# A change to a kernel

A Trainium2 kernel in Tile for eight cores. Each change is traced through the code before it is run; then its result is given, and at the end why.

## The inputs

From the reference program:

~~~python
D_MODEL = 1024
BATCH = 1
SEQ = 2048
DEPTH = 1
CHUNK = 64
A_LEFT_CHUNKS = 8
A_BAND = (A_LEFT_CHUNKS + 1) * CHUNK
HEAD_DIM = 64
MIX_WIDTH = D_MODEL
A_HEADS = 8
A_WIDTH = A_HEADS * HEAD_DIM
B_HEADS = 4
B_WIDTH = B_HEADS * 2 * HEAD_DIM
A_MAX_REL = 128
A_REL_SIZE = 2 * A_MAX_REL + 1
T5_BUCKETS = 32
T5_MAX_DIST = 128
D_FF = 2816
CONV_WIDTH = 3
Q_BLOCK = 128
RMS_EPS = 1e-6
IN_COLS = 3 * A_WIDTH + 3 * B_WIDTH
kernel_name = "hybrid_chunked_diff_convffn_trunk"
_drawn_inputs = setup_float32
def setup_float32(seed: int = 0) -> dict:
    key = jax.random.key(0)
    ks = jax.random.split(key, 20)
    f32 = jnp.float32
    nrm = lambda k, shape, scale: (jax.random.normal(k, shape, f32) * scale)
    return {
        "x": nrm(ks[0], (BATCH, SEQ, D_MODEL), 1.0),
        "attn_norm_g": 1.0 + nrm(ks[1], (DEPTH, D_MODEL), 0.02),
        "w_in": nrm(ks[2], (DEPTH, D_MODEL, IN_COLS), D_MODEL ** -0.5),
        "a_rel_bias": nrm(ks[3], (DEPTH, A_HEADS, A_REL_SIZE), 0.2),
        "t5_bias": nrm(ks[4], (T5_BUCKETS, 2 * B_HEADS), 0.2),
        "lambda_q1": nrm(ks[5], (DEPTH, HEAD_DIM), 0.1),
        "lambda_k1": nrm(ks[6], (DEPTH, HEAD_DIM), 0.1),
        "lambda_q2": nrm(ks[7], (DEPTH, HEAD_DIM), 0.1),
        "lambda_k2": nrm(ks[8], (DEPTH, HEAD_DIM), 0.1),
        "subln_g": 1.0 + nrm(ks[9], (DEPTH, 2 * HEAD_DIM), 0.02),
        "w_out": nrm(ks[10], (DEPTH, MIX_WIDTH, D_MODEL), MIX_WIDTH ** -0.5),
        "ffn_norm_g": 1.0 + nrm(ks[11], (DEPTH, D_MODEL), 0.02),
        "w_up": nrm(ks[12], (DEPTH, D_MODEL, 2 * D_FF), D_MODEL ** -0.5),
        "conv_w": nrm(ks[13], (DEPTH, CONV_WIDTH, 2 * D_FF), CONV_WIDTH ** -0.5),
        "conv_b": nrm(ks[14], (DEPTH, 2 * D_FF), 0.02),
        "w_down": nrm(ks[15], (DEPTH, D_FF, D_MODEL), D_FF ** -0.5),
        "final_norm_g": 1.0 + nrm(ks[16], (D_MODEL,), 0.02),
    }
def setup_float32(seed=0):
    import zlib
    import numpy as np
    out = dict(_drawn_inputs(seed))
    spreads = {}
    factors = {'a_rel_bias': 6.279,
     'lambda_q1': 8.0,
     'lambda_k2': 2.745,
     'subln_g': 4.618,
     'ffn_norm_g': 4.076,
     'conv_b': 4.297,
     'final_norm_g': 2.86}
    for name, (base, spread) in spreads.items():
        noise = np.random.default_rng([zlib.crc32(name.encode()), seed]).standard_normal(out[name].shape)
        drawn = base * np.exp(spread * noise) if base else spread * noise
        out[name] = __import__('jax').numpy.asarray(drawn.astype(out[name].dtype))
    for name, factor in factors.items():
        out[name] = (out[name] * factor).astype(out[name].dtype)
    return out
def setup_inputs():
    return {k: jnp.asarray(v).astype(jnp.bfloat16) for k, v in setup_float32(0).items()}
~~~

## The kernel

This version passes the check below.

~~~python
import numpy as np
import concourse.bass as bass
from concourse import mybir
from concourse.masks import make_identity
from contextlib import ExitStack
BF = mybir.dt.bfloat16
F32 = mybir.dt.float32
I32 = mybir.dt.int32
AF = mybir.ActivationFunctionType
OP = mybir.AluOpType
AX = mybir.AxisListType
CORES = ("core_a", "core_b", "hbm")
GROUPS = [list(range(8))]
S, D, DFF = 2048, 1024, 2816
NT = S // 128
EPS = 1e-6
STARTS = [(-90, 14), (-63, 13), (-45, 12), (-31, 11), (-22, 10), (-15, 9), (-11, 8), (-7, 7), (-6, 6), (-5, 5), (-4, 4), (-3, 3), (-2, 2), (-1, 1), (0, 0), (1, 17), (2, 18), (3, 19), (4, 20), (5, 21), (6, 22), (7, 23), (8, 24), (12, 25), (16, 26), (23, 27), (32, 28), (46, 29), (64, 30), (91, 31)]
N1 = 12
ND = 12
NORM2_MAX = 400.0
BIAS_MAX = 20.0
def t5_bucket_of_rel(rel):
    b = 15
    for lo, bb in STARTS:
        if rel >= lo:
            b = bb
    return b
def input_shard_spec():
    return {
        "a_rel_bias": (None, CORES, None),
        "t5_bias": (None, CORES),
    }
def kernel(tc, ins, outs):
    nc = tc.nc
    out = outs[0]
    x = ins["x"][0]
    pid = nc.partition_id()
    onehot_np = np.zeros((32, 384), np.float32)
    for j in range(383):
        onehot_np[t5_bucket_of_rel(127 - j), j] = 1.0
    onehot_np[15, 383] = 1.0
    onehot_d = nc.inline_tensor(onehot_np, name="t5_onehot")
    par_np = np.zeros((8, 2), np.float32)
    for c in range(8):
        par_np[c, c % 2] = 1.0
    par_d = nc.inline_tensor(par_np, name="parity")
    with ExitStack() as top:
        top.enter_context(tc.manual_schedule())
        const = top.enter_context(tc.sbuf_pool(name="const", bufs=1))
        wpool = top.enter_context(tc.sbuf_pool(name="wpool", bufs=1))
        dram = top.enter_context(tc.tile_pool(name="dram", bufs=1, space=bass.MemoryType.DRAM))
        wup1 = wpool.tile([128, 8, 2, N1 * 128], BF, name="wup1")
        wupv = ins["w_up"][0].rearrange("(k p) (h c) -> k p h c", p=128, h=2)
        ident = const.tile([128, 128], BF, name="ident")
        identf = const.tile([128, 128], F32, name="identf")
        ones_bf = const.tile([128, 128], BF, name="ones_bf")
        onesf = const.tile([1, 128], F32, name="onesf")
        eps_t = const.tile([128, 1], F32, name="eps_t")
        colv = const.tile([128, 2, 128], F32, name="colv")
        gat = const.tile([128, 8], F32, name="gat")
        gfin = const.tile([128, D], BF, name="gfin")
        neglam = const.tile([128, 1], F32, name="neglam")
        par = const.tile([128, 2], F32, name="par")
        x2T = const.tile([128, 8, 2, 130], BF, name="x2T")
        h2T = const.tile([128, 8, 2, 130], BF, name="h2T")
        mhalf = const.tile([128, 4], F32, name="mhalf")
        nc.vector.memset(mhalf[:], -0.5)
        zcol = const.tile([128, 1], F32, name="zcol")
        att = ExitStack()
        ap_ = att.enter_context(tc.sbuf_pool(name="ap", bufs=1))
        wout = ap_.tile([128, 8, D], BF, name="wout")
        xown = ap_.tile([128, 8, 2, 130], BF, name="xown")
        OT = [ap_.tile([128, 8, 2, 130], BF, name=f"OT{h}") for h in range(2)]
        Oin = [ap_.tile([128, 8, 2, 130], BF, name=f"Oin{h}", tag="Oin", bufs=1) for h in range(1)]
        qs = ExitStack()
        qp = qs.enter_context(tc.sbuf_pool(name="qp", bufs=1))
        QT = qp.tile([128, S], BF, name="QT")
        KT = qp.tile([128, 2, S], BF, name="KT")
        V = qp.tile([128, NT, 194], BF, name="V")
        Est = qp.tile([128, 2, 256], BF, name="Est")
        n4 = qp.tile([128, NT, 4], F32, name="n4")
        bchk = qp.tile([128, 1], F32, name="bchk")
        sc = [qp.tile([128, 1], F32, name=f"sc{g}") for g in range(4)]
        pr = ExitStack()
        xp = pr.enter_context(tc.sbuf_pool(name="xp", bufs=1, side="right"))
        pss = ExitStack()
        ps = pss.enter_context(tc.psum_pool(name="ps", bufs=1))
        xT = xp.tile([128, 8, 2064], BF, name="xT")
        win = xp.tile([128, 8, 448], BF, name="win")
        rstd = xp.tile([128, NT], F32, name="rstd")
        ss = xp.tile([128, NT], F32, name="ss")
        sv = xp.tile([128, 2, 128], BF, name="sv")
        sva = xp.tile([8, 128], BF, name="sva")
        rows = xp.tile([128, 2, 384], BF, name="rows")
        rows_d = dram.tile([2, 128, 384], BF, name="rows_d")
        wk = pr.enter_context(tc.sbuf_pool(name="wk", bufs=2, side="right"))
        oh = wk.tile([32, 384], F32, name="oh", bufs=1)
        nc.sync.dma_start(out=oh[:], in_=onehot_d[:])
        t5s = wk.tile([32, 1], BF, name="t5s", bufs=1)
        nc.sync.dma_start(out=t5s[:], in_=ins["t5_bias"][:, :])
        rel = wk.tile([128, 257], BF, name="rel", bufs=1)
        nc.sync.dma_start(out=rel[:], in_=ins["a_rel_bias"][0].to_broadcast([128, 257]))
        nc.scalar.preload_act_table_set("natural_log_exp_and_others")
        w3 = ins["w_in"][0].rearrange("(k p) (s c) -> p k s c", p=128, c=512)
        wv = win[:, :, 0:384].rearrange("p k (s h c) -> p k s h c", s=3, h=2)
        nc.scalar.dma_start(out=win[:, :, 320:448], in_=w3[:, :, 5, bass.ds((pid // 2) * 128, 128)])
        for s_ in range(3):
            nc.scalar.dma_start(out=wv[:, :, s_, 0, :], in_=w3[:, :, s_, bass.ds(pid * 64, 64)])
        for s_ in range(2):
            nc.scalar.dma_start(out=wv[:, :, s_, 1, :], in_=w3[:, :, 3 + s_, bass.ds(pid * 64, 64)])
        bounds = [0, 256, 512, 1024, 1536, 2048]
        for a_, b_ in zip(bounds, bounds[1:]):
            nc.sync.dma_start_transpose(xT[:, :, 16 + a_ : 16 + b_], x[a_:b_, :])
        nc.gpsimd.dma_start(out=sva[:], in_=ins["attn_norm_g"][0].rearrange("(t p) -> t p", p=128))
        make_identity(nc, ident[:])
        nc.vector.tensor_copy(identf[:], ident[:])
        nc.vector.memset(ones_bf[:], 1.0)
        nc.vector.memset(onesf[:], 1.0)
        nc.vector.memset(eps_t[:], EPS)
        nc.vector.memset(xT[:, :, 0:16], 0.0)
        nc.vector.memset(V[:, :, 0:1], 1.0)
        nc.vector.memset(V[:, :, 193:194], 1.0)
        nc.vector.memset(sv[:], 0.0)
        nc.vector.memset(OT[0][:, 0, :, 0:2], 0.0)
        nc.vector.memset(KT[64:128, 0, :], 0.0)
        nc.vector.memset(KT[0:64, 1, :], 0.0)
        nc.sync.dma_start(out=par[:], in_=par_d[bass.ds(pid, 1), :].to_broadcast([128, 2]))
        nc.sync.dma_start(out=sv[0:44, 0, :], in_=ins["conv_w"][0, 0].rearrange("(t p) -> t p", p=128))
        nc.sync.dma_start(out=sv[44:88, 0, :], in_=ins["conv_w"][0, 1].rearrange("(t p) -> t p", p=128))
        nc.sync.dma_start(out=sv[0:44, 1, :], in_=ins["conv_w"][0, 2].rearrange("(t p) -> t p", p=128))
        nc.sync.dma_start(out=sv[44:88, 1, :], in_=ins["conv_b"][0].rearrange("(t p) -> t p", p=128))
        nc.sync.dma_start(out=sv[96:104, 0, :], in_=ins["ffn_norm_g"][0].rearrange("(t p) -> t p", p=128))
        nc.sync.dma_start(out=sv[104:105, 0, :], in_=ins["subln_g"][0:1, :])
        lv = wk.tile([128, 4, 64], BF, name="lv", bufs=1)
        for i, nme in enumerate(("lambda_q1", "lambda_k1", "lambda_q2", "lambda_k2")):
            nc.sync.dma_start(out=lv[:, i, :], in_=ins[nme][0:1, :].to_broadcast([128, 64]))
        nc.sync.dma_start(out=wout[:], in_=ins["w_out"][0].rearrange("(k p) c -> p k c", p=128))
        nc.sync.dma_start(out=gfin[:], in_=ins["final_norm_g"][:].rearrange("(o n) -> o n", o=1).to_broadcast([128, D]))
        for k in range(8):
            nc.sync.dma_start(out=wup1[:, k], in_=wupv[k, :, :, 0 : N1 * 128])
        pga = ps.tile([128, 8], BF, name="pga", tag="w", bufs=5)
        nc.tensor.transpose(pga[:], sva[:], ident[0:8, 0:8])
        nc.vector.tensor_copy(gat[:], pga[:])
        def bias_strips():
            t5f = wk.tile([32, 128], F32, name="t5f", bufs=1)
            nc.vector.tensor_copy(t5f[:], t5s[:].to_broadcast([32, 128]))
            pw = ps.tile([128, 384], F32, name="pw", tag="w", bufs=5)
            nc.tensor.matmul(pw[:], lhsT=t5f[:], rhs=oh[:], start=True, stop=True)
            bd = wk.tile([128, 2, 384], F32, name="bd", bufs=1)
            far = wk.tile([128, 2], F32, name="far", bufs=1)
            nc.vector.tensor_copy(far[:, 0:1], rel[:, 256:257])
            nc.vector.tensor_copy(far[:, 1:2], pw[:, 383:384])
            nc.vector.memset(bd[:, 0, :], 0.0)
            nc.vector.tensor_scalar(bd[:, 0, 0:256], rel[:, 1:257], far[:, 0:1], None, op0=OP.subtract)
            nc.vector.tensor_scalar(bd[:, 1, :], pw[:], far[:, 1:2], None, op0=OP.subtract)
            bmx = wk.tile([128, 1], F32, name="bmx", bufs=1)
            bmn = wk.tile([128, 1], F32, name="bmn", bufs=1)
            bdf = bd[:].rearrange("p a b -> p (a b)")
            nc.vector.tensor_reduce(bmx[:], bdf, axis=AX.X, op=OP.max)
            nc.vector.tensor_reduce(bmn[:], bdf, axis=AX.X, op=OP.min)
            nc.vector.scalar_tensor_tensor(bchk[:], bmn[:], -1.0, bmx[:], op0=OP.mult, op1=OP.max)
            nc.vector.tensor_scalar(bchk[:], bchk[:], NORM2_MAX / BIAS_MAX, None, op0=OP.mult)
            nc.vector.tensor_scalar(bd[:], bd[:], BIAS_MAX, None, op0=OP.min)
            nc.scalar.activation(rows[:], bd[:], AF.Exp)
            nc.gpsimd.dma_start(out=rows_d[:].rearrange("a p b -> p a b"), in_=rows[:])
            for a in range(2):
                base = rows_d[a, :, 127:383]
                src = bass.AP(base.tensor, base.offset, [[383, 128], [1, 256]])
                nc.gpsimd.dma_start(out=Est[:, a, :], in_=src)
        def scale_win():
            for k in range(8):
                nc.vector.tensor_scalar(win[:, k, :], win[:, k, :], gat[:, k : k + 1], None, op0=OP.mult)
        def squares(p):
            xs = xT[:, :, 16 + p * 256 : 16 + (p + 1) * 256]
            xq = wk.tile([128, 8, 256], BF, name="xq", tag="xq", bufs=2)
            nc.scalar.activation(xq[:, 0:3, :], xs[:, 0:3, :], AF.Square)
            nc.vector.tensor_tensor(xq[:, 3:8, :], xs[:, 3:8, :], xs[:, 3:8, :], op=OP.mult)
            return xq
        def rms(p, xq):
            pr_ = ps.tile([128, 2], F32, name="pr", tag="w", bufs=5)
            for j in range(2):
                for k in range(8):
                    nc.tensor.matmul(
                        pr_[:, j : j + 1], lhsT=xq[:, k, j * 128 : (j + 1) * 128], rhs=ones_bf[:, 0:1],
                        start=j == 0 and k == 0, stop=k == 7, skip_group_check=True,
                    )
            sl = slice(p * 2, p * 2 + 2)
            nc.vector.tensor_scalar(ss[:, sl], pr_[:], 1.0 / D, EPS, op0=OP.mult, op1=OP.add)
            nc.gpsimd.tensor_tensor(rstd[:, sl], ss[:, sl], mhalf[:, 0:2], op=OP.pow)
        def proj_mm(t):
            pp = ps.tile([128, 448], F32, name="pp", tag="w", bufs=5)
            for k in range(8):
                nc.tensor.matmul(
                    pp[:], lhsT=xT[:, k, 16 + t * 128 : 16 + (t + 1) * 128], rhs=win[:, k, :],
                    start=k == 0, stop=k == 7,
                )
            qk = wk.tile([128, 256], BF, name="qk", tag="qk", bufs=3)
            nc.vector.tensor_scalar(qk[:], pp[:, 0:256], rstd[:, t : t + 1], None, op0=OP.mult)
            nc.scalar.activation(V[:, t, 1:193], pp[:, 256:448], AF.Copy, scale=rstd[:, t : t + 1])
            return qk
        def proj_tr(t, qk):
            pqk = ps.tile([128, 2, 128], BF, name="pqk", tag="w", bufs=5)
            for h in range(2):
                nc.tensor.transpose(pqk[:, h, :], qk[:, h * 128 : (h + 1) * 128], ident[:])
            cs = slice(t * 128, (t + 1) * 128)
            nc.vector.tensor_copy(QT[:, cs], pqk[:, 0, :])
            nc.vector.tensor_copy(KT[0:64, 0, cs], pqk[0:64, 1, :])
            nc.scalar.copy(KT[64:128, 1, cs], pqk[64:128, 1, :])
            qq = wk.tile([128, 256], F32, name="qq", tag="qq", bufs=2)
            nc.gpsimd.tensor_tensor(qq[:], qk[:], qk[:], op=OP.mult)
            return qq
        def norms(t, qq):
            nc.vector.reduce_sum(n4[:, t, :], qq[:].rearrange("p (a b) -> p a b", a=4), axis=AX.X)
        def guard(g):
            mx = wk.tile([128, 1], F32, name="mx", tag="mx", bufs=2)
            m1 = wk.tile([1, 1], F32, name="m1", tag="m1", bufs=2)
            def a():
                nc.vector.tensor_reduce(
                    mx[:], n4[:, 0 : 4 * g + 4, :].rearrange("p a b -> p (a b)"), axis=AX.X, op=OP.max
                )
                nc.vector.tensor_tensor(mx[:], mx[:], bchk[:], op=OP.max)
            def b():
                pm = ps.tile([1, 128], F32, name="pm", tag="w", bufs=5)
                nc.tensor.matmul(pm[:], lhsT=mx[:], rhs=identf[:], start=True, stop=True)
                nc.vector.tensor_reduce(m1[:], pm[:], axis=AX.X, op=OP.max)
                nc.vector.tensor_scalar(m1[:], m1[:], NORM2_MAX, 0.125, op0=OP.is_le, op1=OP.mult)
            def c():
                pm = ps.tile([128, 1], F32, name="pm2", tag="w", bufs=5)
                nc.tensor.matmul(pm[:], lhsT=onesf[:], rhs=m1[:], start=True, stop=True)
                nc.vector.tensor_copy(sc[g][:], pm[:])
            return a, b, c
        pps = qs.enter_context(tc.sbuf_pool(name="pps", bufs=8))
        def attention(g):
            acc = {}
            strips = [("A", kt, max(kt, 4 * g), min(kt + 4, 4 * g + 3)) for kt in range(max(0, 4 * g - 4), 4 * g + 4)]
            near = []
            for s_ in strips:
                near.append(s_)
                near.append(("B", s_[1], max(s_[1], 4 * g), 4 * g + 3))
            far = [("B", kt, 4 * g, 4 * g + 3) for kt in range(4 * g - 4)]
            diag, near = near[-8:], near[:-8]
            wide = far + near
            strips = []
            while diag or wide:
                if wide:
                    strips.append(wide.pop(0))
                if diag:
                    strips.append(diag.pop(0))
            last = {}
            for which, kt, t0, t1 in strips:
                for t in range(t0, t1 + 1):
                    last[which, t] = kt
            started = set()
            live = {}
            def score(n):
                which, kt, t0, t1 = strips[n]
                nq = (t1 - t0 + 1) * 128
                a = 0 if which == "A" else 1
                st = ps.tile([128, 512], F32, name="st", tag="w", bufs=5)
                nc.tensor.matmul(
                    st[:, :nq], lhsT=KT[:, a, kt * 128 : (kt + 1) * 128],
                    rhs=QT[:, t0 * 128 : (t1 + 1) * 128], start=True, stop=True,
                )
                pt = pps.tile([128, 512], BF, name="ptile", tag="ptile")
                nc.scalar.activation(pt[:, :nq], st[:, :nq], AF.Exp, scale=sc[g][:])
                e0, e1 = max(t0, kt), min(t1, kt + 1)
                if e0 <= e1:
                    cs = slice((e0 - t0) * 128, (e1 - t0 + 1) * 128)
                    es = slice((e0 - kt) * 128, (e1 - kt + 1) * 128)
                    nc.vector.tensor_tensor(pt[:, cs], pt[:, cs], Est[:, a, es], op=OP.mult)
                if which == "A" and t1 == kt + 4:
                    c0 = (t1 - t0) * 128 + 64
                    nc.gpsimd.memset(pt[0:64, c0 : c0 + 64], 0.0)
                live[n] = pt
            def value(n):
                if not acc:
                    acc["A"] = ps.tile([128, 4, 65], F32, name="accA", tag="accA", bufs=1)
                    for i in range(2):
                        acc[i] = ps.tile([128, 2, 129], F32, name=f"accB{i}", tag=f"accB{i}", bufs=1)
                which, kt, t0, t1 = strips[n]
                pt = live.pop(n)
                for t in range(t0, t1 + 1):
                    blk = pt[:, (t - t0) * 128 : (t - t0 + 1) * 128]
                    i = t - 4 * g
                    if which == "A":
                        bank, dst, rhs = "A", acc["A"][:, i, :], V[:, kt, 0:65]
                    else:
                        bank, dst, rhs = i // 2, acc[i // 2][:, i % 2, :], V[:, kt, 65:194]
                    nc.tensor.matmul(
                        dst, lhsT=blk, rhs=rhs, start=bank not in started, stop=kt == last[which, t], skip_group_check=True
                    )
                    started.add(bank)
            ons = []
            def normalise():
                rb_ = pps.tile([128, 4, 1], F32, name="rcb", tag="rcb", bufs=2)
                r0 = pps.tile([128, 4, 1], F32, name="rc0", tag="rc0", bufs=2)
                ra = pps.tile([128, 4, 2], F32, name="rca", tag="rca", bufs=2)
                On = pps.tile([128, 4, 256], BF, name="On", tag="On", bufs=2)
                for b in range(2):
                    nc.vector.reciprocal(rb_[:, 2 * b : 2 * b + 2, :], acc[b][:, :, 128:129])
                nc.vector.reciprocal(r0[:], acc["A"][:, :, 0:1])
                for b in range(2):
                    nc.vector.tensor_tensor(
                        On[:, 2 * b : 2 * b + 2, 128:256], acc[b][:, :, 0:128],
                        rb_[:, 2 * b : 2 * b + 2, :].to_broadcast([128, 2, 128]), op=OP.mult,
                    )
                nc.vector.tensor_tensor(
                    ra[:], r0[:].to_broadcast([128, 4, 2]), par[:].unsqueeze(1).to_broadcast([128, 4, 2]), op=OP.mult
                )
                for q in range(2):
                    nc.vector.tensor_tensor(
                        On[:, :, q * 64 : (q + 1) * 64], acc["A"][:, :, 1:65],
                        ra[:, :, q : q + 1].to_broadcast([128, 4, 64]), op=OP.mult,
                    )
                ons.append(On)
            fin = [lambda: finish_tiles(ons[0][:, 0:2], 4 * g), lambda: finish_tiles(ons[0][:, 2:4], 4 * g + 2)]
            return [(lambda n=n: score(n), lambda n=n: value(n)) for n in range(len(strips))], normalise, fin
        def finish_tiles(On, t0):
            h, s0 = t0 // 8, t0 % 8
            pO = ps.tile([128, 2, 2, 128], BF, name="pO", tag="w", bufs=5)
            for j in range(2):
                for a in range(2):
                    nc.tensor.transpose(pO[:, j, a, :], On[:, j, a * 128 : (a + 1) * 128], ident[:])
            nc.vector.tensor_copy(OT[h][:, s0, :, 2:130], pO[:, 0])
            nc.scalar.copy(OT[h][:, s0 + 1, :, 2:130], pO[:, 1])
            for j in range(2):
                s1, h1 = s0 + 1 + j, h
                if s1 == 8:
                    s1, h1 = 0, h + 1
                if h1 < 2:
                    nc.gpsimd.tensor_copy(OT[h1][:, s1, :, 0:2], OT[h][:, s0 + j, :, 128:130])
        def send(h):
            oin = Oin[0] if h == 0 else ap_.tile([128, 8, 2, 130], BF, name="Oin1", tag="Oin", bufs=1)
            with tc.collective(replica_groups=GROUPS, shared_outs=[oin[:]], sems=1) as cc:
                inc = cc.remote_dma_broadcast_einops(
                    oin[:].rearrange("p r a q -> p r (a q)"), OT[h][:].rearrange("p r a q -> p r (a q)"),
                    remote_sem=cc.sems[0], rearrange="R p S f -> S p R f",
                )
                cc.wait_inc(cc.sems[0], inc, acquire=[oin[:]])
            return oin
        def mix_units(h, oin, mp, ps, wtag, wbufs):
            mixT = mp.tile([128, 8, 130], BF, name="mixT", tag="mixT")
            ov = oin[:].rearrange("p (q two) a c -> p q two a c", two=2)
            diff = mp.tile([128, 4, 130], F32, name="diff", tag="diff")
            sq = mp.tile([128, 4, 130], BF, name="sq", tag="sq")
            rs = mp.tile([128, 4, 130], F32, name="rs", tag="rs")
            sq2 = mp.tile([128, 8, 130], BF, name="sq2", tag="sq2")
            r2 = mp.tile([128, 130], F32, name="r2", tag="r2")
            def u0():
                nc.vector.scalar_tensor_tensor(
                    diff[:], ov[:, :, 1, 1, :], neglam[:], ov[:, :, 0, 1, :], op0=OP.mult, op1=OP.add
                )
                nc.scalar.activation(sq[:], diff[:], AF.Square)
                nc.vector.tensor_tensor(mixT[:, 0:4, :], ov[:, :, 0, 0, :], ov[:, :, 1, 0, :], op=OP.add)
            def u1(q):
                pS = ps.tile([128, 260], F32, name="pS", tag=wtag, bufs=wbufs)
                nc.tensor.matmul(
                    pS[:], lhsT=ones_bf[:], rhs=sq[:, 2 * q : 2 * q + 2, :].rearrange("p a b -> p (a b)"), start=True, stop=True
                )
                rq = rs[:, 2 * q : 2 * q + 2, :].rearrange("p a b -> p (a b)")
                nc.scalar.activation(rq, pS[:], AF.Ln, scale=1.0 / 128, bias=eps_t[:])
                nc.scalar.activation(rq, rq, AF.Exp, scale=-0.5)
                nc.vector.tensor_tensor(
                    mixT[:, 4 + 2 * q : 6 + 2 * q, :], diff[:, 2 * q : 2 * q + 2, :], rs[:, 2 * q : 2 * q + 2, :], op=OP.mult
                )
            def u2(m0):
                m1 = min(8, m0 + 3)
                px = ps.tile([128, 3, 130], F32, name="px", tag=wtag, bufs=wbufs)
                for m in range(m0, m1):
                    for k in range(8):
                        nc.tensor.matmul(
                            px[:, m - m0, :], lhsT=wout[:, k, m * 128 : (m + 1) * 128], rhs=mixT[:, k, :],
                            start=m == m0 and k == 0, stop=k == 7, skip_group_check=True,
                        )
                nc.vector.tensor_tensor(x2T[:, m0:m1, h, :], px[:, : m1 - m0, :], xown[:, m0:m1, h, :], op=OP.add)
                nc.scalar.activation(sq2[:, m0:m1, :], x2T[:, m0:m1, h, :], AF.Square)
            def u3():
                pst = ps.tile([128, 130], F32, name="pst", tag=wtag, bufs=wbufs)
                for m in range(8):
                    nc.tensor.matmul(pst[:], lhsT=ones_bf[:], rhs=sq2[:, m, :], start=m == 0, stop=m == 7)
                nc.scalar.activation(r2[:], pst[:], AF.Ln, scale=1.0 / D, bias=eps_t[:])
                nc.scalar.activation(r2[:], r2[:], AF.Exp, scale=-0.5)
            def u4():
                for m in range(8):
                    nc.vector.scalar_tensor_tensor(
                        h2T[:, m, h, :], x2T[:, m, h, :], colv[:, 0, 96 + m : 97 + m], r2[:], op0=OP.mult, op1=OP.mult
                    )
            return [u0, lambda: u1(0), lambda: u1(1), lambda: u2(0), lambda: u2(3), lambda: u2(6), u3, u4]
        def small_consts():
            for j in range(2):
                pt = ps.tile([128, 128], BF, name="ptv", tag="w", bufs=5)
                nc.tensor.transpose(pt[:], sv[:, j, :], ident[:])
                nc.vector.tensor_copy(colv[:, j, :], pt[:])
            lp = wk.tile([128, 2, 64], F32, name="lp", bufs=1)
            nc.vector.tensor_tensor(lp[:, 0, :], lv[:, 0, :], lv[:, 1, :], op=OP.mult)
            nc.vector.tensor_tensor(lp[:, 1, :], lv[:, 2, :], lv[:, 3, :], op=OP.mult)
            ls = wk.tile([128, 2], F32, name="ls", bufs=1)
            nc.vector.reduce_sum(ls[:], lp[:], axis=AX.X)
            le = wk.tile([128, 2], F32, name="le", bufs=1)
            nc.scalar.activation(le[:], ls[:], AF.Exp)
            nc.vector.tensor_scalar(neglam[:], le[:, 1:2], le[:, 0:1], -0.2, op0=OP.subtract, op1=OP.add)
        def scale_wout():
            nc.vector.tensor_scalar(
                wout[:, 4:8, :], wout[:, 4:8, :], colv[:, 0, 104:105], 0.8, op0=OP.mult, op1=OP.mult
            )
        def run(pairs, fill, ahead=3):
            n, done = len(pairs), 0
            for i in range(min(ahead, n)):
                pairs[i][0]()
            for i in range(n):
                if i + ahead < n:
                    pairs[i + ahead][0]()
                pairs[i][1]()
                upto = (i + 1) * len(fill) // n
                while done < upto:
                    fill[done]()
                    done += 1
        qks, qqs, xqs = {}, {}, {}
        def P(t):
            qks[t] = proj_mm(t)
        def T(t):
            qqs[t] = proj_tr(t, qks.pop(t))
        def N(t):
            norms(t, qqs.pop(t))
        def Q(p):
            xqs[p] = squares(p)
        def R(p):
            rms(p, xqs.pop(p))
        bias_strips()
        Q(0)
        scale_win()
        R(0)
        P(0)
        Q(1)
        P(1)
        T(0)
        R(1)
        P(2)
        T(1)
        N(0)
        P(3)
        T(2)
        N(1)
        Q(2)
        Q(3)
        R(2)
        P(4)
        T(3)
        N(2)
        R(3)
        N(3)
        ga, gb, gc = guard(0)
        ga()
        P(5)
        gb()
        T(4)
        gc()
        for a in range(2):
            nc.vector.memset(Est[64:128, a, 0:64], 0.0)
        N(4)
        p0, norm0, fin0 = attention(0)
        run(p0, [lambda: P(6), lambda: T(5), lambda: (Q(4), N(5)), lambda: P(7), lambda: (T(6), R(4))])
        norm0()
        P(8)
        N(6)
        T(7)
        N(7)
        ga, gb, gc = guard(1)
        ga()
        P(9)
        gb()
        fin0[0]()
        fin0[1]()
        gc()
        Q(5)
        T(8)
        R(5)
        p1, norm1, fin1 = attention(1)
        g2, g3 = guard(2), guard(3)
        run(p1, [
            lambda: P(10), lambda: (T(9), Q(6)), lambda: (N(8), N(9)),
            lambda: P(11), lambda: (T(10), R(6)), lambda: (N(10), Q(7)),
            lambda: P(12), lambda: (T(11), R(7)), lambda: N(11),
            lambda: P(13), lambda: (T(12), g2[0]()), lambda: N(12), lambda: (T(13), g2[1]()),
            lambda: (N(13), g2[2]()),
        ])
        p2, norm2, fin2 = attention(2)
        p3, norm3, fin3 = attention(3)
        norm1()
        P(14)
        for i in range(3):
            p2[i][0]()
        fin1[0]()
        fin1[1]()
        oin0 = send(0)
        P(15)
        T(14)
        for h in range(2):
            nc.gpsimd.tensor_copy(xown[:, :, h, :], xT[:, :, bass.ds(pid * 128 + (h * 1024 + 14), 130)])
        mu = mix_units(0, oin0, ap_, ps, "w", 5)
        fill = [lambda: N(14), lambda: T(15), small_consts, lambda: N(15), g3[0], g3[1], g3[2], scale_wout, mu[0], mu[1], mu[2]]
        run([(lambda: None, v) if i < 3 else (s_, v) for i, (s_, v) in enumerate(p2)], fill)
        for i in range(3):
            p3[i][0]()
        norm2()
        mu[3]()
        mu[4]()
        fin2[0]()
        fin2[1]()
        run([(lambda: None, v) if i < 3 else (s_, v) for i, (s_, v) in enumerate(p3)], mu[5:])
        norm3()
        for f in fin3:
            f()
        oin1 = send(1)
        pr.close()
        w2p = top.enter_context(tc.sbuf_pool(name="w2p", bufs=1, side="right"))
        wup2 = w2p.tile([128, 8, 2, (22 - N1) * 128], BF, name="wup2")
        for k in range(8):
            nc.sync.dma_start(out=wup2[:, k], in_=wupv[k, :, :, N1 * 128 :])
        pss.close()
        qs.close()
        ff = top.enter_context(ExitStack())
        fp = ff.enter_context(tc.sbuf_pool(name="fp", bufs=1, side="right"))
        ps = ff.enter_context(tc.psum_pool(name="psf", bufs=1, reuse_waits="tile"))
        def residual(j, tag):
            po = [ps.tile([128, 512], F32, name=f"po{j}{h}", tag=tag, bufs=2) for h in range(2)]
            for h in range(2):
                for m in range(4):
                    nc.tensor.matmul(
                        po[h][:, m * 128 : (m + 1) * 128], lhsT=x2T[:, h * 4 + m, j, 2:130],
                        rhs=ident[:], start=m == 0, stop=False, skip_group_check=True,
                    )
            return po
        def up(js, i):
            wsrc, il = (wup1, i) if i < N1 else (wup2, i - N1)
            n = len(js)
            pus, t0s, t1s, t2s = [], [], [], []
            for half in range(2):
                pu = ps.tile([128, 2, 130], F32, name="pu", tag="pu", bufs=4)
                for k in range(8):
                    nc.tensor.matmul(
                        pu[:, 0:n, :], lhsT=wsrc[:, k, half, il * 128 : (il + 1) * 128],
                        rhs=h2T[:, k, js[0] : js[0] + n, :], start=k == 0, stop=k == 7,
                    )
                pus.append(pu)
            shape = [128, n, 128]
            for half in range(2):
                c = i + 22 * half
                t0 = fp.tile(shape, F32, name="t0", tag=f"t0{n}", bufs=4 - n)
                nc.scalar.activation(
                    t0[:], pus[half][:, 0:n, 2:130], AF.Identity, scale=colv[:, 1, c : c + 1], bias=colv[:, 1, 44 + c : 45 + c]
                )
                t0s.append(t0)
            for half in range(2):
                c = i + 22 * half
                t1 = fp.tile(shape, F32, name="t1", tag=f"t1{n}", bufs=4 - n)
                nc.vector.scalar_tensor_tensor(
                    t1[:], pus[half][:, 0:n, 1:129], colv[:, 0, 44 + c : 45 + c], t0s[half][:], op0=OP.mult, op1=OP.add
                )
                t1s.append(t1)
            for half in range(2):
                c = i + 22 * half
                t2 = fp.tile(shape, F32, name="t2", tag=f"t2{n}", bufs=2 * ND if n == 1 else 4)
                nc.vector.scalar_tensor_tensor(
                    t2[:], pus[half][:, 0:n, 0:128], colv[:, 0, c : c + 1], t1s[half][:], op0=OP.mult, op1=OP.add
                )
                t2s.append(t2)
            return t2s
        def gate(uv, n, eng):
            sg = fp.tile([128, n, 128], F32, name="sg", tag=f"sg{n}", bufs=4 - n)
            nc.scalar.activation(sg[:], uv[0][:], AF.Silu)
            a = fp.tile([128, n, 128], BF, name="actT", tag=f"actT{n}", bufs=2 * ND if n == 1 else 22 - ND)
            eng.tensor_tensor(a[:], sg[:], uv[1][:], op=OP.mult)
            return a
        def down(po, i, a, j):
            for h in range(2):
                nc.tensor.matmul(
                    po[h][:], lhsT=a[:, j, :], rhs=wd[:, i, h * 512 : (h + 1) * 512],
                    start=False, stop=False, skip_group_check=True,
                )
        def final(j, po):
            ssf = fp.tile([128, 2], F32, name="ssf", tag="ssf", bufs=2)
            for h in range(2):
                jk = fp.tile([128, 512], BF, name="jk", tag="jk", bufs=2)
                nc.scalar.activation(jk[:], po[h][:], AF.Square, scale=1.0 / 32, accum_out=ssf[:, h : h + 1])
            st_ = fp.tile([128, 1], F32, name="st_", tag="st_", bufs=2)
            nc.vector.tensor_tensor(st_[:], ssf[:, 0:1], ssf[:, 1:2], op=OP.add)
            rf = fp.tile([128, 1], F32, name="rf", tag="rf", bufs=2)
            nc.gpsimd.tensor_scalar(rf[:], st_[:], EPS, None, op0=OP.add)
            nc.gpsimd.tensor_tensor(rf[:], rf[:], mhalf[:, 0:1], op=OP.pow)
            y = fp.tile([128, D], BF, name="y", tag="y", bufs=2)
            for h in range(2):
                nc.vector.scalar_tensor_tensor(
                    y[:, h * 512 : (h + 1) * 512], po[h][:], rf[:], gfin[:, h * 512 : (h + 1) * 512], op0=OP.mult, op1=OP.mult
                )
            return y
        def ship(j, y):
            with tc.collective(replica_groups=GROUPS, shared_outs=[recv[:]], sems=1) as cc:
                inc = cc.remote_dma_broadcast_einops(recv[:], y[:], remote_sem=cc.sems[0], repeat="R p f -> S p R f")
                cc.wait_inc(cc.sems[0], inc, acquire=[recv[:]])
            ov = out[0][j * 1024 : (j + 1) * 1024, :].rearrange("(r p) c -> p r c", p=128)
            for q in range(2):
                nc.sync.dma_start(out=ov[:, 4 * q : 4 * q + 4, :], in_=recv[:, 4 * q : 4 * q + 4, :])
        mu = mix_units(1, oin1, ap_, ps, "pj", 2)
        uvs = []
        for i in range(ND):
            uvs.append(up([0], i))
            if i >= ND - len(mu):
                mu[i - (ND - len(mu))]()
        att.close()
        wdp = ff.enter_context(tc.sbuf_pool(name="wdp", bufs=1))
        wd = wdp.tile([128, 22, D], BF, name="wd")
        for a, b in ((0, 4), (4, 8), (8, 13), (13, 18), (18, 22)):
            nc.sync.dma_start(
                out=wd[:, a:b, :], in_=ins["w_down"][0][a * 128 : b * 128, :].rearrange("(k p) c -> p k c", p=128)
            )
        recv = wdp.tile([128, 8, D], BF, name="recv")
        acts0, acts1 = {}, {}
        prev = None
        for i in range(ND, 22):
            uv = up([0, 1], i)
            for _ in range(2):
                if len(acts0) < ND:
                    j = len(acts0)
                    acts0[j] = gate(uvs[j], 1, nc.gpsimd)
            if prev is not None:
                acts1[i - 1] = gate(prev, 2, nc.gpsimd)
            prev = uv
        acts1[21] = gate(prev, 2, nc.gpsimd)
        po0 = residual(0, "po")
        po1 = residual(1, "pj")
        def down0(i):
            if i < ND:
                down(po0, i, acts0[i], 0)
            else:
                down(po0, i, acts1[i], 0)
        def down1(i):
            down(po1, i, acts1[i], 0 if i < ND else 1)
        d0 = list(range(22))
        d1 = list(range(ND, 22)) + list(range(ND))
        prev = None
        for i in range(ND):
            uv = up([1], i)
            if prev is not None:
                acts1[i - 1] = gate(prev, 1, nc.gpsimd if i < 8 else nc.vector)
            prev = uv
            if d0:
                for j in d0[:3]:
                    down0(j)
                d0 = d0[3:]
                if not d0:
                    y0 = final(0, po0)
                    ship(0, y0)
            else:
                for j in d1[:2]:
                    down1(j)
                d1 = d1[2:]
        acts1[ND - 1] = gate(prev, 1, nc.vector)
        for j in d1:
            down1(j)
        y1 = final(1, po1)
        ship(1, y1)
~~~

## The check

Each version is built for the chip and then run in the instruction-level simulator with its race detector on. The run must end, and the outputs must be finite and agree with the reference within bounds. A version can fail by a data race, a semaphore race, a deadlock, NaN or inf, wrong values, a read of memory that it has not written, or a refusal by the build. The simulator fills memory that was never written with NaN and refuses most reads of bytes that still belong to an earlier tile. Tile gives a tile its slot at its first write; tiles of one tag take their slots in the order in which the code first writes them, while other ready work may be reordered; a deadlock over slots is found when the kernel is built.

## Change 1, to the kernel above

~~~diff
--- before.py
+++ after.py
@@ -8,6 +8,7 @@
 I32 = mybir.dt.int32
 AF = mybir.ActivationFunctionType
 OP = mybir.AluOpType
+ET = mybir.EngineType
 AX = mybir.AxisListType
 CORES = ("core_a", "core_b", "hbm")
 GROUPS = [list(range(8))]
@@ -81,6 +82,7 @@
         n4 = qp.tile([128, NT, 4], F32, name="n4")
         bchk = qp.tile([128, 1], F32, name="bchk")
         sc = [qp.tile([128, 1], F32, name=f"sc{g}") for g in range(4)]
+        flag = [qp.tile([1, 1], I32, name=f"flag{h}") for h in range(2)]
         pr = ExitStack()
         xp = pr.enter_context(tc.sbuf_pool(name="xp", bufs=1, side="right"))
         pss = ExitStack()
@@ -93,6 +95,7 @@
         sva = xp.tile([8, 128], BF, name="sva")
         rows = xp.tile([128, 2, 384], BF, name="rows")
         rows_d = dram.tile([2, 128, 384], BF, name="rows_d")
+        badd_d = dram.tile([2, 128, 384], F32, name="badd_d")
         wk = pr.enter_context(tc.sbuf_pool(name="wk", bufs=2, side="right"))
         oh = wk.tile([32, 384], F32, name="oh", bufs=1)
         nc.sync.dma_start(out=oh[:], in_=onehot_d[:])
@@ -160,8 +163,10 @@
             nc.vector.tensor_reduce(bmn[:], bdf, axis=AX.X, op=OP.min)
             nc.vector.scalar_tensor_tensor(bchk[:], bmn[:], -1.0, bmx[:], op0=OP.mult, op1=OP.max)
             nc.vector.tensor_scalar(bchk[:], bchk[:], NORM2_MAX / BIAS_MAX, None, op0=OP.mult)
-            nc.vector.tensor_scalar(bd[:], bd[:], BIAS_MAX, None, op0=OP.min)
-            nc.scalar.activation(rows[:], bd[:], AF.Exp)
+            nc.sync.dma_start(out=badd_d[:].rearrange("a p b -> p a b"), in_=bd[:])
+            bdc = wk.tile([128, 2, 384], F32, name="bdc", bufs=1)
+            nc.vector.tensor_scalar(bdc[:], bd[:], BIAS_MAX, None, op0=OP.min)
+            nc.scalar.activation(rows[:], bdc[:], AF.Exp)
             nc.gpsimd.dma_start(out=rows_d[:].rearrange("a p b -> p a b"), in_=rows[:])
             for a in range(2):
                 base = rows_d[a, :, 127:383]
@@ -224,6 +229,8 @@
                 nc.tensor.matmul(pm[:], lhsT=mx[:], rhs=identf[:], start=True, stop=True)
                 nc.vector.tensor_reduce(m1[:], pm[:], axis=AX.X, op=OP.max)
                 nc.vector.tensor_scalar(m1[:], m1[:], NORM2_MAX, 0.125, op0=OP.is_le, op1=OP.mult)
+                if g % 2:
+                    nc.vector.tensor_scalar(flag[g // 2][:], m1[:], 0.0625, None, op0=OP.is_lt)
             def c():
                 pm = ps.tile([128, 1], F32, name="pm2", tag="w", bufs=5)
                 nc.tensor.matmul(pm[:], lhsT=onesf[:], rhs=m1[:], start=True, stop=True)
@@ -315,9 +322,9 @@
                 ons.append(On)
             fin = [lambda: finish_tiles(ons[0][:, 0:2], 4 * g), lambda: finish_tiles(ons[0][:, 2:4], 4 * g + 2)]
             return [(lambda n=n: score(n), lambda n=n: value(n)) for n in range(len(strips))], normalise, fin
-        def finish_tiles(On, t0):
+        def finish_tiles(On, t0, tag="w", bufs=5):
             h, s0 = t0 // 8, t0 % 8
-            pO = ps.tile([128, 2, 2, 128], BF, name="pO", tag="w", bufs=5)
+            pO = ps.tile([128, 2, 2, 128], BF, name="pO", tag=tag, bufs=bufs)
             for j in range(2):
                 for a in range(2):
                     nc.tensor.transpose(pO[:, j, a, :], On[:, j, a * 128 : (a + 1) * 128], ident[:])
@@ -329,6 +336,83 @@
                     s1, h1 = 0, h + 1
                 if h1 < 2:
                     nc.gpsimd.tensor_copy(OT[h1][:, s1, :, 0:2], OT[h][:, s0 + j, :, 128:130])
+        def guarded(h):
+            unsafe = nc.values_load(
+                flag[h][0:1, 0:1], engines=[ET.PE, ET.Activation, ET.DVE, ET.Pool, ET.SP], min_val=0, max_val=1
+            )
+            with tc.If(unsafe > 0):
+                badd = pps.tile([128, 2, 256], F32, name="badd", tag="badd", bufs=1)
+                for a in range(2):
+                    base = badd_d[a, :, 127:383]
+                    nc.sync.dma_start(
+                        out=badd[:, a, :], in_=bass.AP(base.tensor, base.offset, [[383, 128], [1, 256]])
+                    )
+                    nc.vector.tensor_scalar(badd[:, a, :], badd[:, a, :], 8.0, None, op0=OP.mult)
+                    nc.vector.memset(badd[64:128, a, 0:64], -1e30)
+                edge = pps.tile([128, 128], F32, name="edge", tag="edge", bufs=1)
+                nc.vector.memset(edge[:], 0.0)
+                nc.vector.memset(edge[0:64, 64:128], -1e30)
+                for t in range(8 * h, 8 * h + 8):
+                    if t % 2 == 0:
+                        On = pps.tile([128, 2, 256], BF, name="Ong", tag="Ong", bufs=1)
+                    for a in range(2):
+                        first = max(0, t - 4) if a == 0 else 0
+                        chunks = [(k0, min(k0 + 4, t + 1)) for k0 in range(first, t + 1, 4)]
+                        def scores(k0, k1):
+                            st = ps.tile([128, 512], F32, name="sg_", tag="accB1", bufs=1)
+                            extra = [(kt, badd[:, a, (t - kt) * 128 : (t - kt + 1) * 128]) for kt in range(k0, k1) if t - kt < 2]
+                            if a == 0 and k0 <= t - 4 < k1:
+                                extra.append((t - 4, edge[:]))
+                            nc.tensor.matmul(
+                                st[:, : (k1 - k0) * 128], lhsT=QT[:, t * 128 : (t + 1) * 128],
+                                rhs=KT[:, a, k0 * 128 : k1 * 128], start=True, stop=not extra, skip_group_check=True,
+                            )
+                            for kt, b in extra:
+                                nc.tensor.matmul(
+                                    st[:, (kt - k0) * 128 : (kt - k0 + 1) * 128], lhsT=b, rhs=identf[:],
+                                    start=False, stop=True, skip_group_check=True,
+                                )
+                            return st
+                        mc = pps.tile([128, 4], F32, name="mc", tag="mc", bufs=2)
+                        nm = pps.tile([128, 1], F32, name="nm", tag="nm", bufs=2)
+                        for c, (k0, k1) in enumerate(chunks):
+                            st = scores(k0, k1)
+                            nc.vector.tensor_reduce(mc[:, c : c + 1], st[:, : (k1 - k0) * 128], axis=AX.X, op=OP.max)
+                        nc.vector.tensor_reduce(nm[:], mc[:, 0 : len(chunks)], axis=AX.X, op=OP.max)
+                        nc.vector.tensor_scalar(nm[:], nm[:], -0.125, None, op0=OP.mult)
+                        acc = ps.tile([128, 129], F32, name="accg", tag="accB0", bufs=1)
+                        width = 65 if a == 0 else 129
+                        v0 = 0 if a == 0 else 65
+                        for k0, k1 in chunks:
+                            n = (k1 - k0) * 128
+                            st = scores(k0, k1)
+                            pt = pps.tile([128, 512], BF, name="pg", tag="pg", bufs=1)
+                            nc.scalar.activation(pt[:, :n], st[:, :n], AF.Exp, scale=0.125, bias=nm[:])
+                            pT = ps.tile([128, 512], BF, name="pTg", tag="accA", bufs=1)
+                            for j in range(k1 - k0):
+                                nc.tensor.transpose(
+                                    pT[:, j * 128 : (j + 1) * 128], pt[:, j * 128 : (j + 1) * 128], ident[:]
+                                )
+                            pq = pps.tile([128, 512], BF, name="pqg", tag="pqg", bufs=1)
+                            nc.vector.tensor_copy(pq[:, :n], pT[:, :n])
+                            for j in range(k1 - k0):
+                                nc.tensor.matmul(
+                                    acc[:, :width], lhsT=pq[:, j * 128 : (j + 1) * 128], rhs=V[:, k0 + j, v0 : v0 + width],
+                                    start=k0 + j == first, stop=k0 + j == t,
+                                )
+                        rg = pps.tile([128, 1], F32, name="rg", tag="nm", bufs=2)
+                        if a == 0:
+                            nc.vector.reciprocal(rg[:], acc[:, 0:1])
+                            for q in range(2):
+                                nc.vector.tensor_scalar(
+                                    On[:, t % 2, q * 64 : (q + 1) * 64], acc[:, 1:65], rg[:], par[:, q : q + 1],
+                                    op0=OP.mult, op1=OP.mult,
+                                )
+                        else:
+                            nc.vector.reciprocal(rg[:], acc[:, 128:129])
+                            nc.vector.tensor_scalar(On[:, t % 2, 128:256], acc[:, 0:128], rg[:], None, op0=OP.mult)
+                    if t % 2 == 1:
+                        finish_tiles(On, t - 1, "accA", 1)
         def send(h):
             oin = Oin[0] if h == 0 else ap_.tile([128, 8, 2, 130], BF, name="Oin1", tag="Oin", bufs=1)
             with tc.collective(replica_groups=GROUPS, shared_outs=[oin[:]], sems=1) as cc:
@@ -492,6 +576,7 @@
             p2[i][0]()
         fin1[0]()
         fin1[1]()
+        guarded(0)
         oin0 = send(0)
         P(15)
         T(14)
@@ -511,6 +596,7 @@
         norm3()
         for f in fin3:
             f()
+        guarded(1)
         oin1 = send(1)
         pr.close()
         w2p = top.enter_context(tc.sbuf_pool(name="w2p", bufs=1, side="right"))
~~~

### Trace

1. The diff, in order.
 - `ET` names the engine enum.
 - `flag` adds two [1,1] I32 tiles in `qp`.
 - `badd_d` adds a DRAM tile [2,128,384] F32.
 - `bias_strips` stores the unclipped `bd` to `badd_d` on the SP queue and clips into a new tile `bdc` before the Exp.
 - `guard(g)` writes `flag[g // 2]` for odd g.
 - `finish_tiles` takes a tag and a slot count for `pO`.
 - `guarded(h)` loads the flag into registers of five engines. Under `tc.If` it recomputes query tiles 8h to 8h+7 with a max-subtracted softmax, using PSUM tags accA, accB0 and accB1 and new tags in `pps`.
 - It is called after `fin1` and after `fin3`, each time before `send`.

2. `bias_strips`. Is `bd` fully written before the store? `memset(bd[:, 0, :], 0.0)` and the two `tensor_scalar` lines fill both halves. `bd` is no longer modified afterwards, since the clip now writes `bdc`. Exp then reads `bdc`, a full [128,2,384] tile, so `rows` and `Est` hold the same numbers as before. The DMA has F32 on both sides, so SP may issue it without a cast.

3. Flag. After its last line `m1` is 0.125 when the maximum is at most 400, otherwise 0. `is_lt 0.0625` therefore gives 0 when safe and 1 when unsafe, inside the declared 0..1. Guard 1 writes `flag[0]` in `gb()` before `fin0`. Guard 3 writes `flag[1]` in the fill of the p2 run. Both precede their `values_load`, and both loads come before `qs.close()`. The operand is a tracked tile, so Tile orders the DVE write before the register loads.

4. Which way does the branch go? `a_rel_bias` has a standard deviation near 0.2 × 6.279 = 1.26. A difference of two of 257 values per head is roughly 8 at most, so `bchk` is about 8 × 20 = 160. For q and k, the 64 columns have variance near 1 and the squared norm is around 64, with extremes near 130. Both are below 400. The expected flag is 0 on every core, so the outputs come from the original path. The body must still build and schedule, and the wait state after the skipped block must be right.

5. PSUM banks. Tag w has 5 slots, and accA, accB0 and accB1 have one each: 8 banks. New users: `sg_` is 512 × 4 = 2048 bytes, exactly one bank; `accg` is 129 × 4 = 516; `pTg` and `pO` are 512 × 2 = 1024. Slots are padded to a bank, so the total stays 8.

6. Could a slot be held on entry? For `guarded(0)`, attention 1's accumulators are last read in `norm1()`. Attention 2 creates its own only at its first `value`, in the run after `send(0)`; the three hoisted p2 scores use tag w and `ptile` only. For `guarded(1)`, `norm3()` has read the last accumulators. No foreign holder remains.

7. Slots inside the body. First trip, h=0, t=0, a=0: chunks [(0,1)]; `sg_` is written, reduced and freed; `accg` takes accB0; a second `sg_` feeds Exp; `pTg` takes accA, is copied to `pqg`, then freed. Middle trip, t=5, a=0: first=1, chunks (1,5) and (5,6); `accg` lives across both, while `sg_` and `pTg` turn over on other tags. Last trip, t=15, a=1: four chunks, the last (12,16), so `mc` fills columns 0..3 of 4. `pO` at odd t takes accA after the last `pTg` was copied. Tag nm alternates `nm` and `rg` over two slots, and each `nm` is read by Exp before its slot returns. No cycle forms.

8. Indices and operands. The `badd_d` read ends at 127 + 383·127 + 255 = 49023, inside 128·384 = 49152. Its raw `bass.AP` uses the tile's own tensor and offset, so the store is the writer named by that tensor. Element (p, i) is row p, column 127 − p + i, the same key-by-query layout as `Est`. The F32 `badd` times `identf` transposes it into query-by-key, matching `QT` as stationary operand. `edge[0:64, 64:128]` matches the mask of `pt[0:64, c0 : c0 + 64]`. Transposes are BF into BF. The two scalar pointers `rg` and `par` are both F32. No GpSimd instruction touches PSUM: its only work here is the halo copy between SBUF tiles.

9. Accumulation. `scores` sets start only on the first matmul of the bank, and later bias matmuls land on columns whose bits are set, so they add, as the Trainium skill states on its PSUM page. `accg` is a lone group in its bank.

10. SBUF is tight enough to add up, bytes per partition.
 - const: 256 + 512 + 256 + 512 + 4 + 1024 + 32 + 2048 + 4 + 8 + 4160 + 4160 + 16 + 4 = 12996. wup1: 49152.
 - ap: 16384 + 4160 + 8320 + 4160 + 9880 (mix tiles) = 42904.
 - qp with flags: 4096 + 8192 + 6208 + 1024 + 256 + 4 + 16 + 8 = 19804.
 - pps: 8192 + 128 + 4096 = 12416, plus new 2048 + 512 + 1024 + 32 + 8 + 1024 + 1024 = 5672, giving 18088.
 - xp: 33024 + 7168 + 128 + 512 + 256 + 1536 = 42624.
 - wk: about 21560, with `bdc` 3072.
 The sum is about 207130. The Trainium skill's SBUF page gives about 208 KiB usable, 212992. Roughly 5.8 KB remain, and rounding some thirty small tiles up by at most 32 bytes takes under 1 KB. It fits.

11. Ordering around `If`. `OT[h]` is written by `fin1` or `fin3`, perhaps rewritten in the block, then read by `send(h)`. At t0=6, h=0 the halo goes to `OT[1][:, 0, :, 0:2]`; `send(1)` comes far later. All five engines that work in the body hold the register, so they agree on the branch. No collective is inside the block, so cores could differ without stalling a peer. No tile first written inside is read outside, so a skipped body leaves no unwritten read. How Tile balances its semaphores over a skipped block is not in the printed lines, and no manual semaphore is added.

12. Weighing. The riskiest new access is the conditional reuse of accA, accB0 and accB1 between the attention groups. It closes because `norm1()` or `norm3()` reads the old tiles first and the next `acc` is created only in a later `value(0)`. The data path with a zero flag is unchanged. Residual doubt lies in the builder's handling of the conditional and the modest space margin. The forecast is a pass.

Verdict before the run: it passes the check (chance of passing: 73 in 100).

### Result

The version passed the check.

## Why change 1 passed

A near version deadlocked:

~~~text
concourse.bass_interp.DeadlockException: Deadlock detected!
Tile pg_1083 (needed by I-1059, BassTileConditionalBlock from kernel.py::343) is waiting for a slot of tag 'ptile' of pool 'pps' (bufs=8); only 3 of that tag's slots are held (by ptile_1016, ptile_1020, ptile_1025), but this control-flow block can't start until as many are free as its body uses.
If the tiles on a line above must be live at the same time, raise bufs= for their tag or give some of them another tag.
Core 0, ins I-1687, InstRemoteDMABroadcastHostgenTriggerAnt from kernel.py::418 deadlocked waiting for instruction I-1059, BassTileConditionalBlock from kernel.py::343 to start in instruction I-1687
[cut]
~~~

From that version to this one (the hunks that bear on the fault; 4 others are left out):

~~~diff
--- before.py
+++ after.py
@@ -387,12 +387,12 @@
                             n = (k1 - k0) * 128
                             st = scores(k0, k1)
-                            pt = pps.tile([128, 512], BF, name="pg", tag="ptile")
+                            pt = pps.tile([128, 512], BF, name="pg", tag="pg", bufs=1)
                             nc.scalar.activation(pt[:, :n], st[:, :n], AF.Exp, scale=0.125, bias=nm[:])
-                            pT = ps.tile([128, 512], BF, name="pTg", tag="w", bufs=5)
+                            pT = ps.tile([128, 512], BF, name="pTg", tag="accA", bufs=1)
                             for j in range(k1 - k0):
                                 nc.tensor.transpose(
                                     pT[:, j * 128 : (j + 1) * 128], pt[:, j * 128 : (j + 1) * 128], ident[:]
                                 )
-                            pq = pps.tile([128, 512], BF, name="pqg", tag="ptile")
+                            pq = pps.tile([128, 512], BF, name="pqg", tag="pqg", bufs=1)
                             nc.vector.tensor_copy(pq[:, :n], pT[:, :n])
                             for j in range(k1 - k0):
~~~

The place most likely to break is the entry to the `tc.If` block of `guarded(0)`. Just before it, `p2[i][0]()` runs for three scores, and their matching `value` calls come only after `send(0)`. Those three live `ptile` slots cannot be freed until the block has run.

The near version wrote `pg` and `pqg` under tag `ptile`. Its message says 3 of 8 slots are held and that the block cannot start until as many are free as its body uses. Five were free, so the body needed more than five, likely all eight, as `pg` and `pqg` rotate through them. The held tiles `ptile_1016`, `ptile_1020` and `ptile_1025` are likely the three hoisted scores. The send then waits for the block.

The deciding rule comes from the message. This version gives the block `tag="pg", bufs=1` and `tag="pqg", bufs=1`, so those scores no longer count against it. Its PSUM tags accA, accB0 and accB1 are free at entry: `norm1()` has read the old accumulators and attention 2 creates its own in its first `value`. The kernel before the change has the same early scores, but no conditional block between them and their values. That the unsafe arm computes right values is not shown: the expected flag is 0.

On a chip. No chip run of this version is shown, and a pass in the simulator leaves that open.

The trace in hindsight. The forecast was right. Step 6 decided it: "the three hoisted p2 scores use tag w and `ptile` only", while the body uses accA, accB0, accB1 and its own `pps` tags. It did not state the rule that the block waits for all its slots at entry. The byte sums recount as written. Step 7 is false in "`accg` takes accB0; a second `sg_` feeds Exp": a slot is given at first write, and the first `accg` matmul comes after the second `sg_`, the Exp and the `pqg` copy. The result settles step 12's doubts on the builder's conditional and the space margin. Step 4's flag of 0 is an estimate from the input scales; neither run prints it.

To carry over. When a Tile conditional block is added between early-issued producers and their later consumers, check every tag its body uses for slots still held at entry by tiles that the body does not use: as the message puts it, the block can't start until as many are free as its body uses.
